# A change to a kernel

A Trainium2 kernel in raw Bass. Each change is traced through the code before it is run; then its result is given, and at the end why.

## The inputs

From the reference program:

~~~python
D_MODEL = 1024
BATCH = 1
SEQ = 512
DEPTH = 2
DEC_BATCH = 8
DEC_SEQ = 8
PAST_LEN = 2048
PAGE_SIZE = 128
N_MIXERS = 2
N_ATTN_LAYERS = (DEPTH + N_MIXERS - 1) // N_MIXERS
N_REC_LAYERS = DEPTH // N_MIXERS
N_HEADS = 16
QK_NOPE = 64
QK_ROPE = 32
V_HEAD = 64
Q_LORA = 512
KV_LORA = 256
ROPE_THETA = 10000.0
SOFTMAX_SCALE = (QK_NOPE + QK_ROPE) ** -0.5
Q_BLOCK = 128
LRU_WIDTH = D_MODEL
N_LRU_BLOCKS = 8
LRU_BLOCK = LRU_WIDTH // N_LRU_BLOCKS
LRU_C = 8.0
REC_CONV_W = 4
D_FF = 3 * D_MODEL
FFN_CONV_W = 3
EPS = 1e-6
kernel_name = "hybrid_mla_rglru_convffn_step"
~~~

The reference program's inputs, by name, type and shape:

~~~text
x_prompt: float32 [1, 512, 1024]
x_sample: float32 [8, 8, 1024]
cache_ckv: float32 [1, 160, 128, 256]
cache_krope: float32 [1, 160, 128, 32]
page_table: int32 [8, 16]
state_lru_h: float32 [1, 8, 1024]
state_lru_conv: float32 [1, 8, 3, 1024]
state_ffn_conv: float32 [2, 8, 2, 3072]
norm_mix: float32 [2, 1024]
norm_ffn: float32 [2, 1024]
attn_w_down: float32 [1, 1024, 800]
attn_g_q_lora: float32 [1, 512]
attn_w_uq: float32 [1, 512, 1536]
attn_g_kv_lora: float32 [1, 256]
attn_g_qn: float32 [1, 64]
attn_g_qr: float32 [1, 32]
attn_g_kn: float32 [1, 64]
attn_g_kr: float32 [1, 32]
attn_w_uk: float32 [1, 256, 16, 64]
attn_w_uv: float32 [1, 256, 16, 64]
attn_w_o: float32 [1, 1024, 1024]
rec_w_in: float32 [1, 1024, 2048]
rec_conv_w: float32 [1, 4, 1024]
rec_conv_b: float32 [1, 1024]
rec_w_a: float32 [1, 8, 128, 128]
rec_b_a: float32 [1, 8, 128]
rec_w_i: float32 [1, 8, 128, 128]
rec_b_i: float32 [1, 8, 128]
rec_lambda: float32 [1, 1024]
rec_w_out: float32 [1, 1024, 1024]
ffn_w_up: float32 [2, 1024, 6144]
ffn_conv_w: float32 [2, 3, 3072]
ffn_conv_b: float32 [2, 3072]
ffn_w_down: float32 [2, 3072, 1024]
~~~

## The kernel

This version passes the check below. Parts that the changes do not touch are left out, as marked.

~~~python
from contextlib import ExitStack
import concourse.bass as bass
from concourse import mybir
F32 = mybir.dt.float32
F32R = mybir.dt.float32r
I32 = mybir.dt.int32
BF16 = mybir.dt.bfloat16
ALU = mybir.AluOpType
ACT = mybir.ActivationFunctionType
AX = mybir.AxisListType
P = 128
D = 1024
DC = D // P
TP, NB, TS = 512, 8, 8
TN = NB * TS
T = TP + TN
HT = T // 2
NH, DN, DR, DV = 16, 64, 32, 64
# ... lines 19 to 25 left out
RW, FW = 4, 3
# ... lines 27 to 37 left out
UQ_CHUNK = [0, 8, 1, 2, 9, 3, 10, 4, 5, 11, 6, 7]
# ... lines 39 to 47 left out
RING, LEAD = 4, 2
R0, R1, XN, AP_ = 0, 9216, 17280, 26496
ARENA = 35136
A_UK, A_CKV, A_OT, A_V, A_QC, A_P = 0, 5120, 8576, 13184, XN, AP_
# ... lines 52 to 56 left out
def build(nc, I, O):
    with ExitStack() as ctx:
# ... lines 59 to 64 left out
        raw = sb("raw", [P, RING, 1024])
        wlo = nc.alloc_sbuf_tensor_at("wlo", [P, RING, 1024], F32R, offset=raw_at)
        whi = sb("whi", [P, RING, 1024], F32R)
# ... lines 68 to 70 left out
        arena = sb("arena", [P, ARENA])
# ... lines 72 to 96 left out
        def f32(v):
            return v.bitcast(F32)
# ... lines 99 to 114 left out
        xn_hi = area(XN, DC, T, dt=F32R)
        xn_lo = area(XN + DC * T, DC, T, dt=F32R)
# ... lines 117 to 119 left out
        w_hi, w_lo, w_lh, w_used = sem("w_hi"), sem("w_lo"), sem("w_lh"), sem("w_used")
        acc_free = [sem(f"acc_free{i}") for i in range(2)]
        block = ctx.enter_context(nc.Block())
        def load_tile(sp, t, src, it=0):
            if t >= RING:
                sp.wait_ge(w_used, t - RING + 1 + 4 * it)
            if t == UK0 + 1 + RING:
                sp.wait_ge(w_lo, UK0 + 2)
            sp.dma_start(raw[:, t % RING, :].rearrange("p (k n) -> p k n", n=P), src).then_inc(w_loaded[t % 4], 16)
        def split_hi(act, t, it=0):
            act.wait_ge(w_loaded[t % RING], loaded(t) + 16 * it)
            if t >= RING:
                act.wait_ge(w_used, t - RING + 1 + 4 * it)
            act.copy(whi[:, t % RING, :], raw[:, t % RING, :]).then_inc(w_hi, 1)
        def split_hi_half(act, t, h):
            if h == 0:
                act.wait_ge(w_loaded[t % RING], loaded(t))
                act.wait_ge(w_used, t - RING + 1)
            c = slice(512 * h, 512 * h + 512)
            ins = act.copy(whi[:, t % RING, c], raw[:, t % RING, c])
            if h:
                ins.then_inc(w_hi, 1)
        def split_lo_half(pool, t, h):
            if h == 0:
                pool.wait_ge(w_hi, t + 1)
            c = slice(512 * h, 512 * h + 512)
            ins = pool.tensor_tensor(wlo[:, t % RING, c], raw[:, t % RING, c], f32(whi[:, t % RING, c]), ALU.subtract)
            ins.then_inc(w_lo if h else w_lh, 1)
        def split_lo(pool, t, it=0):
# ... lines 149 to 154 stand in the diff
                pe.matmul(o, wh, b, start=False, stop=False, skip_group_check=resumed)
            for o, a in zip(out, xh):
                mm = pe.matmul(o, wl, a, start=False, stop=last, skip_group_check=resumed)
            return mm
        def halves(v):
            return [v[:, 0:HT], v[:, HT:T]]
        def acc(p):
            return [ps[:, 2 * p, 0:HT], ps[:, 2 * p + 1, 0:HT]]
        def tile_product(pe, t, a, xh, xl, it=0, at=0, kn=8, ready=None, part=None):
            if t:
                pe.wait_ge(w_lo, t + 1 + 4 * it)
            if a >= 2:
                pe.wait_ge(acc_free[a % 2], a // 2 + 2 * it)
            wh = whi[:, t % RING, :].rearrange("p (k n) -> p k n", n=P)
            wl = wlo[:, t % RING, :].rearrange("p (k n) -> p k n", n=P)
            both = ready or kn < 8 or part
            for h in (slice(0, 2),) if both else (slice(0, 1), slice(1, 2)):
                for k in part or range(kn):
                    if ready:
                        ready(k)
                    mm = product(pe, acc(a % 2)[h], wh[:, at + k, :], wl[:, at + k, :],
                                 halves(xh[:, k, :])[h], halves(xl[:, k, :])[h], k == 0, k == kn - 1)
            return mm
        def low_last_product(pe, t, a, xh, xl, ready=None, part=range(8), out=None, low=None):
            pe.wait_ge(w_hi, t + 1)
            if out is None:
                pe.wait_ge(acc_free[a % 2], a // 2)
            wh = whi[:, t % RING, :].rearrange("p (k n) -> p k n", n=P)
            wl = wlo[:, t % RING, :].rearrange("p (k n) -> p k n", n=P)
            out = out or acc(a % 2)
            turns = (slice(0, 2),) if ready else (slice(0, 1), slice(1, 2))
            for g in turns:
                for k in part:
                    if ready:
                        ready(k)
                    for o, h, l in zip(out[g], halves(xh[:, k, :])[g], halves(xl[:, k, :])[g]):
                        pe.matmul(o, wh[:, k, :], h, start=k == 0, stop=False)
                        pe.matmul(o, wh[:, k, :], l, start=False, stop=False)
            low = part if low is None else low
            if low:
                pe.wait_ge(w_lo, t + 1)
            for g in turns:
                for k in low:
                    for o, h in zip(out[g], halves(xh[:, k, :])[g]):
                        mm = pe.matmul(o, wl[:, k, :], h, start=False, stop=k == 7)
# ... lines 200 to 204 left out
        class Chain:
            def __init__(self, eng, s, base=0):
                self.eng, self.s, self.n = eng, s, base
            def __call__(self, ins):
                ins.then_inc(self.s, 1)
# ... lines 210 to 214 left out
        n_ln = sem("n_ln")
        n_rs = sem("n_rs")
        n_hi = sem("n_hi")
        n_lo = sem("n_lo")
# ... lines 219 to 221 left out
        def norm_high(act, i, c):
            act.activation(xn_hi[:, c, :], xT[:, c, :], ACT.Copy, scale=gain(i, c)).then_inc(n_hi, 1)
# ... lines 224 to 228 left out
        def norm_chunk_dve(dve, i, c):
            dve.wait_ge(n_hi, DC * i + c + 1)
            dve.scalar_tensor_tensor(out=xn_lo[:, c, :], in0=xT[:, c, :], scalar=gain(i, c),
                                     in1=f32(xn_hi[:, c, :]), op0=ALU.mult, op1=ALU.subtract).then_inc(n_lo, 1)
# ... lines 233 to 249 left out
        def norm_ready(pe, i):
            return lambda k: pe.wait_ge(n_lo, DC * i + k + 1)
        def add_x(dve, t, d, bank=None):
            dve.wait_ge(w_used, t + 1)
# ... lines 254 to 315 left out
        def input_sums(pe):
            pe.wait_ge(xt_ev, 3)
            for i in range(XTOK):
                n = P if i < 4 else TN
                pe.wait_ge(x_dg1, i + 1)
                mm = pe.matmul(ps[:, 6 + i // 4, (i % 4) * P:(i % 4) * P + n], ones[0:n, :], diag[0:n, i, 0:n],
                               start=True, stop=True)
            mm.then_inc(n_ss, 1)
# ... lines 324 to 331 left out
        def input_root(act):
            act.wait_ge(n_ss, 1)
            act.activation(rs[0][:, 0:TP], ps[:, 6, :], ACT.Ln, bias=EPS, scale=1.0 / D)
            act.activation(rs[0][:, TP:T], ps[:, 7, 0:TN], ACT.Ln, bias=EPS, scale=1.0 / D).then_inc(n_ln, 1)
            act.wait_ge(n_ln, 1)
# ... lines 337 to 372 left out
        d_f, d_hi, d_lo, d_ch = sem("d_f"), sem("d_hi"), sem("d_lo"), sem("d_ch")
# ... lines 374 to 387 left out
                pe.wait_ge(d_ln, 1)
            n = P if c < 6 else DR
            ones_product(pe, bank, ones[0:n, 0:n], src[0:n, :], n=n).then_inc(d_ss, 1)
        def down_add(pool, c):
            pool.wait_ge(d_sq, c + 1)
            if c in (2, 3):
# ... lines 394 to 415 stand in the diff
            pe.wait_ge(s_cst, 16)
            ones_product(pe, 6, rotm[0:DR, 0:DR], krw[0:DR, 1, :], n=DR).then_inc(kr_rot, 1)
        def rows_out(pe, a, blocks):
            pe.wait_ge(d_f, 6)
            pe.wait_ge(kr_ok, 1)
            pe.wait_ge(acc_free[a % 2], a // 2)
# ... lines 422 to 431 left out
        def down_act(act):
            for t in range(7):
                split_hi(act, t + LEAD)
# ... lines 435 to 455 left out
        def down_low(dve, c):
            dve.wait_ge(d_hi, c + 1)
            hi, lo = (cq_hi[:, c, :], cq_lo[:, c, :]) if c < 4 else (ckv_hi[:, c - 4, :], ckv_lo[:, c - 4, :])
            dve.tensor_tensor(lo, down_dst(c), f32(hi), ALU.subtract).then_inc(d_lo, 1)
        def down_evacuate(dve, t):
            dve.wait_ge(w_used, t + 1)
# ... lines 462 to 523 left out
        def load_uq(sp, t):
            sp.wait_ge(w_used, t - RING + 1)
# ... lines 526 to 535 left out
        def load_latent(sp, t, name, k):
            sp.wait_ge(w_used, t - RING + 1)
            if t - RING in (UK0, UK0 + 1):
                sp.wait_ge(w_lo, t - RING + 1)
            sp.dma_start(raw[:, t % RING, :], I[name][0, k * P:(k + 1) * P].rearrange("p h d -> p (h d)"))\
              .then_inc(w_loaded[t % RING], 16)
        def uk_high(act, k):
            t = UK0 + k
            act.wait_ge(w_loaded[t % RING], loaded(t))
            act.copy(uk[:, 0, k, 0:768], raw[:, t % RING, 0:768])
            act.copy(uk[:, 0, k, 896:1152], raw[:, t % RING, 768:1024]).then_inc(w_hi, 1)
        def uk_low(pool, k):
            t = UK0 + k
            pool.wait_ge(w_hi, t + 1)
            pool.tensor_tensor(uk[:, 1, k, 0:768], raw[:, t % RING, 0:768], f32(uk[:, 0, k, 0:768]), ALU.subtract)
            pool.tensor_tensor(uk[:, 1, k, 896:1152], raw[:, t % RING, 768:1024], f32(uk[:, 0, k, 896:1152]),
                               ALU.subtract).then_inc(w_lo, 1)
        def uk_turn(pe, k, a):
            t = UK0 + k
            pe.wait_ge(w_loaded[t % RING], loaded(t))
# ... lines 556 to 559 left out
            mm.then_inc(w_used, 1)
        def uk_turned(act, k, a):
            act.wait_ge(w_used, UK0 + k + 1)
# ... lines 563 to 583 left out
        def uq_pe(pe):
            for p in range(12):
                mm = tile_product(pe, UQ_TILE[p], UQ_ACC[p], cq_hi, cq_lo, at=4 * (p % 2), kn=4,
                                  ready=(lambda k: pe.wait_ge(d_lo, k + 1)) if p == 0 else None)
                mm.then_inc(w_used if p % 2 else u_half, 1)
# ... lines 589 to 638 left out
        def uq_evacuate(dve, p):
            a = UQ_ACC[p]
            if p % 2:
                dve.wait_ge(w_used, UQ_TILE[p] + 1)
# ... lines 643 to 648 left out
        def uq_finish(dve, p):
# ... lines 650 to 652 left out
            if c < 8:
                for k in range(2):
                    r = slice(DN * k, DN * k + DN)
                    ins = dve.scalar_tensor_tensor(out=qc[0:DN, 2 * c + k, :], in0=qraw[r, p % 2, :],
                                                   scalar=smallg[r, G_QNS:G_QNS + 1], in1=rs[p % 2][r, :],
                                                   op0=ALU.mult, op1=ALU.mult)
                ins.then_inc(u_f, 1)
# ... lines 660 to 674 left out
        def uq_place(eng, q):
            r = ROPES.index(q)
            eng.wait_ge(u_ch, 3 * r + 2)
            for k in range(4):
                part = slice(DR * k, DR * k + DR)
                ins = eng.tensor_tensor(qc[DN:DN + DR, 4 * (UQ_CHUNK[q] - 8) + k, :], qt[0][part, :], qt[1][part, :], ALU.add)
            ins.then_inc(u_ch, 1)
# ... lines 682 to 711 left out
        def value_block(pe, i):
            if i == 0:
                pe.wait_ge(w_lo, UV0 + 2)
# ... lines 715 to 745 left out
        def values_pe(pe):
# ... lines 747 to 757 left out
            pe.transpose(ps[0:n, 0, 0:P], ckv[:, 0, TP:T], ident).then_inc(w_used, 2)
            pe.transpose(ps[0:n, 0, P:2 * P], ckv[:, 1, TP:T], ident)
            pe.transpose(ps[0:n, 0, KL:KL + DR], krw_rope[:, TP:T], ident[0:DR, 0:DR]).then_inc(on_ps, 1)
# ... lines 761 to 768 left out
        def values_dve(dve):
            key_evacuate(dve, 0)
            uq_done(dve, 11)
            for odd in range(2):
                pick = lambda v: v.rearrange("p (h o) t -> p h o t", o=2)[:, :, odd, :]
                ins = dve.tensor_scalar(pick(qs[DN * odd:DN * odd + DN, :, :]), pick(qc[0:DN, :, TP:T]),
                                        smallg[0:DN, G_KN:G_KN + 1], None, ALU.mult)
            ins.then_inc(qs_ok, 1)
            value_kept(dve, dve.tensor_copy, 2, v_dve)
            value_kept(dve, dve.tensor_copy, 3, v_dve)
            for k in range(4):
                ins = dve.tensor_copy(kcat[DN:DN + DR, k, :], krw_rope[:, :])
            ins.then_inc(k_rope, 1)
# ... lines 782 to 791 left out
            for j in range(4):
                dve.wait_ge(qa_hi, j + 1)
                dve.tensor_tensor(head_turn(qabs[1], j), ps[:, QA_BANK[j], :].rearrange("p (h b t) -> p b h t", h=8, b=NB),
                                  f32(head_turn(qabs[0], j)), ALU.subtract).then_inc(qa_lo, 1)
# ... lines 796 to 820 left out
        def key_pair(pe, j):
            if j >= 1:
                pe.wait_ge(k_ln, j)
            else:
                pe.wait_ge(w_lo, UK0 + 2)
# ... lines 826 to 844 left out
        def key_norm(dve, j):
# ... lines 846 to 848 left out
            for k in range(2):
                r = slice(DN * k, DN * k + DN)
                ins = dve.scalar_tensor_tensor(out=kcat[0:DN, (2 * j + k) % 4, :], in0=kflat[j][r, :],
                                               scalar=smallg[r, G_KN:G_KN + 1], in1=rs[0][r, :],
                                               op0=ALU.mult, op1=ALU.mult)
            ins.then_inc(k_cat, 1)
# ... lines 855 to 864 left out
        def new_scores(pe, h):
            if h == 8:
                pe.wait_ge(p_nev, 1)
            pe.matmul(ps[0:TN, 7, (h % 8) * TN:(h % 8 + 1) * TN], kcat[0:96, h % 4, TP:T], qc[0:96, h, TP:T],
# ... lines 869 to 877 left out
        def attend(pe, heads):
# ... lines 879 to 881 left out
            for kb in range(4):
                for h in heads:
                    r = slice(DV * (h % 2), DV * (h % 2) + DV)
                    mm = pe.matmul(ps[r, 6, kb * P:TP], vals[:, kb, h * DV:(h + 1) * DV], pT[h % 4][:, kb, kb * P:TP],
# ... lines 886 to 937 left out
        def prompt_dve(dve):
            for u in range(UNITS + 1):
# ... lines 940 to 949 left out
                    m = (v % 4 + 1) * P
                    dve.wait_ge(p_exp, v + 1)
                    dve.reciprocal(cols[:, 8 + v % 4:9 + v % 4], cols[:, 4 + v % 4:5 + v % 4]).then_inc(p_inv, 1)
                    dve.wait_ge(p_inv, v + 1)
                    dve.tensor_scalar(pr[v % 4][:, 0:m], pr[v % 4][:, 0:m], cols[:, 8 + v % 4:9 + v % 4], None,
                                      ALU.mult).then_inc(p_ok, 1)
# ... lines 956 to 962 stand in the diff
                    if u in (32, UNITS - 1):
                        new_block(dve, 0 if u == 32 else 1)
                    if u == 32:
                        dve.memset(cpg[:, 0:PAGES, KL:KL + 1], 1.0).then_inc(s_init, 1)
            lo_dve(dve, 0, 0, 0)
            query_low(dve, 0, 0, True)
            outputs(dve, 7)
        def outputs(dve, j):
# ... lines 971 to 973 left out
            dve.tensor_copy(oT[:, j, 0:TP], ps[:, 6, :]).then_inc(p_oev, 1)
        def new_block(dve, g):
            dve.wait_ge(p_n, 8 * g + 8)
            for b in range(NB):
                ins = dve.tensor_tensor(snew[0:TN, b, g * 64:(g + 1) * 64].rearrange("p (h t) -> p h t", h=8),
                                        ps[0:TN, 7, :].rearrange("p (h b t) -> p b h t", h=8, b=NB)[:, b],
                                        nmask[:, b * TS:(b + 1) * TS].unsqueeze(1).to_broadcast([TN, 8, TS]), ALU.add)
            ins.then_inc(p_nev, 1)
# ... lines 982 to 1014 left out
        def page_load(sp, b, par, i, free):
# ... lines 1016 to 1019 left out
            elif (free and i >= 4) or i >= 8 or (par and not free):
# ... lines 1021 to 1126 left out
        def query_low(dve, b, par, first):
# ... lines 1128 to 1134 left out
            dve.tensor_tensor(qr_s[DR:2 * DR, par, :], snew[DN:DN + DR, bass.ds(b, 1), :].rearrange("p a q -> p (a q)"),
                              f32(qr_s[2 * DR:3 * DR, par, :]), ALU.subtract).then_inc(q_lo, 1)
# ... lines 1137 to 1180 left out
        def lo_dve(dve, b, par, i):
# ... lines 1182 to 1187 left out
            dve.tensor_tensor(ct_all(ct_lo, i), ps[:, 4 - i % 2, 0:n], f32(ct_all(ct_hi, i)), ALU.subtract).then_inc(t_lo, 1)
# ... lines 1189 to 1200 left out
        def group_pool(pool, b, g):
# ... lines 1202 to 1208 left out
            pool.tensor_tensor(dst, a_sb[g % 2].rearrange("p a (h t) -> p (a h) t", t=TS),
                               ssq[:, g % 2, :].unsqueeze(2).to_broadcast([P, 4 * NH, TS]), ALU.mult).then_inc(g_s1, 1)
        LO_PAGES = [3, 4, 6, 7, 14, 15]
        def sample_pool(pool):
            rope_pool(pool, 0, 0)
            for n in range(PAGES * NB):
# ... lines 1215 to 1224 left out
                if n // PAGES == LAST and n % PAGES in LO_PAGES:
# ... lines 1226 to 1228 left out
                    pool.wait_ge(w_lo, WO0 + m // 2 + 1) if m % 2 else pool.wait_ge(w_lh, m // 2 + 4)
# ... lines 1230 to 1245 left out
        def tail_dve(dve, b, par, i):
# ... lines 1247 to 1257 left out
            if 6 <= i <= 9:
# ... lines 1259 to 1261 left out
                dve.tensor_tensor(v, v, mb.unsqueeze(1).to_broadcast([P, len(PARTS[i - 6]), HQ]),
                                  ALU.subtract).then_inc(x_sub, 1)
# ... lines 1264 to 1268 left out
            if i == 15:
                dve.wait_ge(x_ct, b + 1)
                for k in range(2):
                    ins = dve.tensor_copy(ctxT[:, k, :, bass.ds(b * TS, TS)],
                                          ps[:, 7, k * P:(k + 1) * P].rearrange("p (h t) -> p h t", t=TS))
                ins.then_inc(x_cev, 1)
# ... lines 1275 to 1336 left out
        def wo_first(pe, d, ks):
            if ks[0] == 0:
                pe.wait_ge(w_lo, WO0 + d + 1)
# ... lines 1340 to 1345 left out
            wh, wl = wo_tile(d)
# ... lines 1347 to 1349 left out
        def wo_second(pe, d):
            if d >= 2:
                pe.wait_ge(acc_free[(WO0 + d) % 2], (WO0 + d + AOFF) // 2)
            wh, wl = wo_tile(d)
# ... lines 1354 to 1359 left out
        def wo_both(pe, d):
            pe.wait_ge(w_lo, WO0 + d + 1)
            pe.wait_ge(acc_free[(WO0 + d) % 2], (WO0 + d + AOFF) // 2)
            wh, wl = wo_tile(d)
# ... lines 1364 to 1370 left out
        def prompt_low(pool, c):
            pool.wait_ge(o_pl, 2 * c + 1)
            pool.tensor_tensor(o1_lo[:, c, 0:HT], oT[:, c, 0:HT], f32(o1_hi[:, c, :]), ALU.subtract).then_inc(o_pl, 1)
        def wo_add(dve, d):
            t = WO0 + d
            dve.wait_ge(w_used, t + 1)
# ... lines 1377 to 1402 left out
        def sample_dve(dve):
# ... lines 1404 to 1417 left out
            dve.tensor_copy(oT[:, :, TP:T], ps[:, 6, :].rearrange("p (c t) -> p c t", c=DC)).then_inc(o_ev, 1)
            for c in range(DC):
                dve.wait_ge(d_hi, c + 7)
                dve.tensor_tensor(o2_lo[:, c, :], oT[:, c, HT:T], f32(o2_hi[:, c, :]), ALU.subtract).then_inc(d_lo, 1)
# ... lines 1422 to 1461 left out
        def attention_out_pe(pe):
            for d in range(DC):
                (wo_second if d < 4 else wo_both)(pe, d).then_inc(w_used, 1)
        def rec_out_pe(pe):
# ... lines 1466 to 1473 left out
            low_last_product(pe, OUT0, OUT0 + AOFF, h_hi, h_lo, part=last, ready=chunk_ready).then_inc(w_used, 1)
            low_last_product(pe, OUT0 + 1, OUT0 + 1 + AOFF, h_hi, h_lo, part=last).then_inc(w_used, 1)
            low_last_product(pe, OUT0 + 2, OUT0 + 2 + AOFF, h_hi, h_lo, part=last, out=third, low=range(DC)).then_inc(w_used, 1)
            states_pe(pe)
            for d in range(3, DC):
                low_last_product(pe, OUT0 + d, OUT0 + d + AOFF, h_hi, h_lo).then_inc(w_used, 1)
# ... lines 1480 to 1490 left out
        S = {k: sem(f"f_{k}") for k in ("nat", "par", "parev", "conv", "silu", "h", "ch", "tail", "tailev", "store")}
# ... lines 1492 to 1534 left out
        def pair_sum(dve, l, t0, s, p, i):
# ... lines 1536 to 1539 left out
            if i == 0:
                dve.wait_ge(w_loaded[t % RING], loaded(t) + 16 * it)
                dve.wait_ge(w_loaded[(t + 1) % RING], loaded(t + 1) + 16 * it)
                dve.tensor_tensor(s_raw[b][:, 0, :], a21, a22, ALU.add).then_inc(f_sum, 1)
            elif i == 1:
                dve.tensor_tensor(a21, a11, a21, ALU.subtract).then_inc(f_sum, 1)
            elif i == 2:
                dve.wait_ge(f_sum, SUM0 + 4 * n + 1)
                dve.tensor_tensor(s_raw[b][:, 1, :], s_raw[b][:, 0, :], a11, ALU.subtract).then_inc(f_sum, 1)
            else:
                dve.wait_ge(f_sum, SUM0 + 4 * n + 3)
                dve.tensor_tensor(s_raw[b][:, 2, :], a12, s_raw[b][:, 1, :], ALU.subtract).then_inc(f_sum, 1)
# ... lines 1552 to 1574 left out
        def pair_low(pool, l, t0, s, p):
# ... lines 1576 to 1581 left out
            def sum_low(i):
                pool.tensor_tensor(s_lo_op[b][:, i, :], s_raw[b][:, i, :], f32(s_hi(b, i)), ALU.subtract).then_inc(f_lo, 1)
            def half_low(half, u, s_):
                pool.tensor_tensor(half(wlo, u), half(raw, u), f32(half(whi, u)), ALU.subtract).then_inc(s_, 1)
            def second_low(u):
                pool.wait_ge(w_hi, u + 1 + 4 * it)
                half_low(second_half, u, w_lo)
            pool.wait_ge(f_sum, SUM0 + 4 * n + 3)
            pool.wait_ge(w_hi, t + 1 + 4 * it)
# ... lines 1591 to 1599 left out
            pool.wait_ge(w_hi, t + 2 + 4 * it)
# ... lines 1601 to 1604 left out
        def pair_product(pe, bank, wh, wl, op, ks, first, last, resumed=True, low=None):
            wh, wl = wh.rearrange("p (k n) -> p k n", n=P), wl.rearrange("p (k n) -> p k n", n=P)
# ... lines 1607 to 1620 left out
        def eight_pe(pe, l, t0, s, p):
            t, it, n = pair_of(l, t0, s, p)
            every = range(HK)
            for i in range(2):
                u, x, y = t + i, 2 - 2 * i, 3 - 2 * i
                left, right = [first_half(v, u) for v in (whi, wlo)], [second_half(v, u) for v in (whi, wlo)]
                pe.wait_ge(w_hi, u + 1 + 4 * it)
                pe.wait_ge(acc_free[1 - i], (u + AOFF) // 2 + 2 * it)
                pair_product(pe, x, *left, B11, every, True, True, False, (w_lo, u + 1 + 4 * it)).then_inc(f_ps, 1)
# ... lines 1630 to 1632 left out
                pair_product(pe, x, *right, B22, every, False, True).then_inc(w_used, 1)
        def eight_add(dve, l, t0, s, p, norm):
            t, it, n = pair_of(l, t0, s, p)
            for i in range(2):
# ... lines 1637 to 1640 left out
                dve.wait_ge(w_used, t + i + 1 + 4 * it)
# ... lines 1642 to 1644 left out
        def pair_pe(pe, l, t0, s, p, between=None):
# ... lines 1646 to 1664 left out
            pe.wait_ge(w_hi, t + 1 + 4 * it)
# ... lines 1666 to 1681 left out
            if p == 0:
# ... lines 1683 to 1685 left out
                pair_product(pe, y, *a12, B21, late, False, True, False).then_inc(w_used, 1)
# ... lines 1687 to 1695 left out
            pe.wait_ge(w_hi, t + 2 + 4 * it)
# ... lines 1697 to 1702 left out
            if p:
                if b == 0:
                    pe.wait_ge(*acc_0)
                pair_product(pe, y, *a12, B21, every, True, True, False, a12_low).then_inc(w_used, 1)
            added(3 if apart(l, s, p) else 5 if b == 0 else 4)
            pair_product(pe, x, *a22, T4, every, False, True, True, a22_low).then_inc(w_used, 1)
        def add(dve, p, i, j, bank, sem_=None):
            v = xT[:, 2 * p + i, j * HT:(j + 1) * HT]
            ins = dve.tensor_tensor(v, v, ps[:, bank, 0:HT], ALU.add)
            if sem_:
                ins.then_inc(sem_, 1)
# ... lines 1714 to 1719 left out
        def pair_add(dve, l, t0, s, p, norm):
# ... lines 1721 to 1742 left out
            def right():
                dve.wait_ge(w_used, t + 1 + 4 * it)
# ... lines 1745 to 1769 left out
            dve.wait_ge(w_used, t + 2 + 4 * it)
# ... lines 1771 to 1804 left out
        def ffn_pe(pe, l, t0, i):
            def up(s, r, first):
                for j in range(2):
                    t = t0 + 2 * j
                    it = s * 6 + r
                    tile_product(pe, t, t + AOFF, xn_hi, xn_lo, it,
                                 ready=norm_ready(pe, i) if first and j == 0 else None).then_inc(w_used, 1)
# ... lines 1812 to 1818 left out
                    tile_product(pe, t + 1, t + AOFF + 1, xn_hi, xn_lo, it).then_inc(w_used, 1)
# ... lines 1820 to 1924 left out
        def ffn_dve(dve, l, t0, nxt):
# ... lines 1926 to 1931 left out
            def up(s, r):
                R = (l * THIRDS + s) * 4 + r
                for j in range(2):
# ... lines 1935 to 1943 left out
                    dve.wait_ge(w_used, t + 1 + 4 * it)
# ... lines 1945 to 1953 left out
                    dve.wait_ge(w_used, t + 2 + 4 * it)
# ... lines 1955 to 1969 left out
            def first_operands(R, r):
                hi, rw, lo = t_hi_op[:, r, :, :], t_raw[r], t_lo_op[r]
                dve.tensor_tensor(rw[:, T1, :], hf[:, 0, HT:T], hf[:, 0, 0:HT], ALU.subtract).then_inc(f_raw, 1)
# ... lines 1973 to 1975 left out
                dve.tensor_tensor(lo[:, T1, :], rw[:, T1, :], f32(hi[:, T1, :]), ALU.subtract).then_inc(S["h"], 1)
            def second_operands(s, R, r):
                hi, rw, lo = t_hi_op[:, r, :, :], t_raw[r], t_lo_op[r]
                dve.tensor_tensor(rw[:, T3, :], hf[:, 1, HT:T], hf[:, 0, HT:T], ALU.subtract).then_inc(f_raw, 1)
# ... lines 1980 to 1982 left out
                dve.tensor_tensor(rw[:, T4, :], hf[:, 1, 0:HT], rw[:, T2, :], ALU.subtract).then_inc(f_raw, 1)
# ... lines 1984 to 1986 left out
                dve.tensor_tensor(lo[:, B21:B22 + 1, :], hf[:, 1, :].rearrange("p (a n) -> p a n", a=2),
                                  f32(hi[:, B21:B22 + 1, :]), ALU.subtract).then_inc(S["h"], 1)
                dve.wait_ge(f_cast, 4 * R + 4)
                dve.tensor_tensor(lo[:, T3:T4 + 1, :], rw[:, T3:T4 + 1, :], f32(hi[:, T3:T4 + 1, :]),
                                  ALU.subtract).then_inc(S["h"], 1)
# ... lines 1992 to 2030 left out
        XP = RW - 1
        XW = TP + XP
        XS = XP + TS
        XB = XW + NB * XS
        XC = XB - XP
        xrb = area(R1, 2, XB)
# ... lines 2037 to 2044 left out
        mm_ = [rs[2], area(A_P + 5120, T)]
        HL = (1 + NB) * (1 + XP)
        hl = area(A_P, DC, HL)
# ... lines 2048 to 2053 left out
        r_c1, r_sc, r_q = sem("r_c1"), sem("r_sc"), sem("r_q")
        r_conv, r_hi, r_lo, r_ga, r_gi, r_ta, r_ti, r_a, r_m, r_y, r_ge, r_yh, r_yl = (
            sem("r_conv"), sem("r_hi"), sem("r_lo"), sem("r_ga"), sem("r_gi"), sem("r_ta"), sem("r_ti"),
            sem("r_a"), sem("r_m"), sem("r_y"), sem("r_ge"), sem("r_yh"),
            sem("r_yl"))
# ... lines 2059 to 2082 left out
        def xr_t(n):
            return REC0 + (2 * n - 1 if n else 0)
        def gb_t(n):
            return REC0 + (2 * n + 2 if n < DC - 1 else 2 * n + 1)
# ... lines 2087 to 2099 left out
        def rec_gates(pe, n):
# ... lines 2101 to 2104 left out
            for g, (bank, free) in enumerate(gates):
                if n >= 1:
                    pe.wait_ge(free, n)
                for i, h in enumerate(halves(xch[:, n % 2, :])):
# ... lines 2109 to 2111 left out
            for g, (bank, free) in enumerate(gates):
                for i, l in enumerate(halves(xcl[:, n % 2, :])):
                    mm = pe.matmul(ps[:, bank + i, 0:HT], gw[:, g, 0, n, :], l, start=False, stop=True)
                mm.then_inc((r_ga, r_gi)[g], 1)
        def rec_pe(pe):
            for n in range(DC + 1):
                if n < DC:
                    t = xr_t(n)
                    low_last_product(pe, t, t + AOFF, xn_hi, xn_lo, ready=norm_ready(pe, 2) if n == 0 else None)\
                        .then_inc(w_used, 1)
# ... lines 2122 to 2124 left out
                if n == 1:
                    pe.wait_ge(n_ln, 3)
                if n > 1:
                    rec_gates(pe, n - 1)
                t = gb_t(n - 1)
                low_last_product(pe, t, t + AOFF, xn_hi, xn_lo).then_inc(w_used, 1)
# ... lines 2131 to 2134 left out
        def rec_gates_act(act, n):
# ... lines 2136 to 2140 left out
            if n >= 2:
                act.wait_ge(r_sc, n - 1)
# ... lines 2143 to 2151 left out
            act.activation(mm_[n % 2], aa[n % 2], ACT.Square).then_inc(r_a, 1)
# ... lines 2153 to 2155 left out
        def rec_cast(act, n):
            act.wait_ge(r_conv, n + 1)
            src, dst = prompt_new(xcv[:, n % 2, :], 0), xch[:, n % 2, :]
            act.copy(dst[:, 0:TP], src[0])
            act.copy(dst[:, TP:T].rearrange("p (b t) -> p b t", t=TS), src[1]).then_inc(r_hi, 1)
        def rec_act(act):
            for n in range(DC + 3):
                if n < DC:
                    split_hi(act, xr_t(n) + LEAD)
# ... lines 2165 to 2169 left out
                if n % 2 and n >= 3:
                    for m in rec_pair(n - 3):
                        t = gb_t(m)
# ... lines 2173 to 2177 left out
                if n == DC + 1:
                    split_hi(act, OUT0 + LEAD)
                if 1 <= n <= DC:
                    split_hi(act, gb_t(n - 1) + LEAD)
                if n < DC:
                    t = xr_t(n)
                    act.wait_ge(acc_free[t % 2], (t + AOFF) // 2 + 1)
                    if n >= 2:
                        act.wait_ge(r_lo, n - 1)
# ... lines 2187 to 2192 stand in the diff
                    rec_gates_act(act, n - 1)
                if n < DC - 1:
                    rec_cast(act, n)
                if n % 2 == 0 and 2 <= n <= DC:
                    for m in rec_pair(n - 2):
                        act.wait_ge(r_m, m + 1)
                        act.activation(mm_[m % 2], mm_[m % 2], ACT.Sqrt, scale=-1.0).then_inc(r_q, 1)
        def rec_new(v):
            return v[:, TP:T].rearrange("p (b t) -> p b t", t=TS)
        def rec_conv(dve, n, ch):
            t = xr_t(n)
            buf, out = xrb[:, n % 2, :], xcv[:, n % 2, 0:XC]
            if n >= 2:
                dve.wait_ge(r_conv, n - 1)
            ch(dve.tensor_copy(buf[:, XW:XB].rearrange("p (b t) -> p b t", t=XS)[:, :, 0:XP],
                               rpar[:, n, R_CS:R_CS + NB * XP].rearrange("p (b w) -> p b w", b=NB)))
# ... lines 2209 to 2217 stand in the diff
                                               scalar=rpar[:, n, R_CW + k:R_CW + k + 1], in1=out,
                                               op0=ALU.mult, op1=ALU.add)
                if k < RW - 1:
                    ch(ins)
            ins.then_inc(r_conv, 1)
        def rec_input(dve, n):
# ... lines 2224 to 2226 left out
            dve.scalar_tensor_tensor(out=v[:, 0:TP], in0=v[:, 0:TP], scalar=1.0, in1=xp_, op0=ALU.add, op1=ALU.mult)
            dve.scalar_tensor_tensor(out=rec_new(v), in0=rec_new(v), scalar=1.0, in1=xs_, op0=ALU.add, op1=ALU.mult)
            dve.wait_ge(r_a, 2 * n + 2)
            dve.scalar_tensor_tensor(out=mm_[n % 2], in0=mm_[n % 2], scalar=1.0, in1=th, op0=ALU.add,
                                     op1=ALU.mult).then_inc(r_m, 1)
        def rec_scan(dve, n, ch):
            a, v, m = aa[n % 2], ri[n % 2], mm_[n % 2]
            dve.wait_ge(r_q, n + 1)
            ch(dve.scalar_tensor_tensor(out=v, in0=v, scalar=0.5, in1=m, op0=ALU.mult, op1=ALU.mult))
            a0, b0 = rec_new(a)[:, :, 0:1], rec_new(v)[:, :, 0:1]
            h0 = rpar[:, n, R_H:R_H + NB].unsqueeze(2)
            ch(dve.tensor_tensor(cols[:, 16:24].unsqueeze(2), a0, h0, ALU.mult))
# ... lines 2239 to 2244 stand in the diff
        def rec_branch(dve, n):
            t = gb_t(n)
            dve.wait_ge(w_used, t + 1)
# ... lines 2248 to 2253 stand in the diff
        def rec_low(eng, n):
            eng.wait_ge(r_yh, n + 1)
            eng.tensor_tensor(h_lo[:, n, :], yh[:, n % 2, :], f32(h_hi[:, n, :]), ALU.subtract).then_inc(r_yl, 1)
        def rec_dve(dve, ch):
            ch(dve.memset(xrb[:, :, 0:XP], 0.0))
            dve.wait_ge(n_rs, 3)
            for n in range(DC + 2):
# ... lines 2261 to 2263 left out
                    rec_conv(dve, n, ch)
                if n % 2 and n >= 3:
                    for m in rec_pair(n - 3):
                        rec_scan(dve, m, ch)
                if n < DC - 1:
# ... lines 2269 to 2274 stand in the diff
                    for m in range(DC - 4, DC - 2):
# ... lines 2276 to 2288 stand in the diff
                    pool.wait_ge(r_m, DC)
                if n < DC:
                    pool.wait_ge(r_hi, n + 1)
                    src, hi, lo = prompt_new(xcv[:, n % 2, :], 0), f32(xch[:, n % 2, :]), xcl[:, n % 2, :]
# ... lines 2293 to 2299 stand in the diff
        def gw_pool(pool):
            for g in range(2):
                pool.wait_ge(res_h, g + 1)
                pool.tensor_tensor(gw[:, g, 1, :, :].rearrange("p a b -> p (a b)"), gw_raw[:, g, :],
                                   f32(gw[:, g, 0, :, :]).rearrange("p a b -> p (a b)"), ALU.subtract)\
                    .then_inc(res_l, 1)
        def states_pe(pe):
            for c in range(DC):
                mm = pe.transpose(ps[0:HL, 6 + c // 4, (c % 4) * P:(c % 4 + 1) * P], hl[:, c, :], ident)
            mm.then_inc(rp_ps, 1)
        def states_dve(dve):
            dve.wait_ge(rp_ps, 2)
            dve.tensor_copy(hn[0:HL, :].rearrange("p (a b) -> p a b", a=2), ps[0:HL, 6:8, :]).then_inc(rp_ev, 1)
        def rec_store(sp):
# ... lines 2314 to 2316 left out
            sp.dma_start(O["lru_conv_prompt"][0, 0], hn[1 + NB:1 + NB + XP, :]).then_inc(s_onat, 16)
            for w in range(XP):
                row = 1 + NB + XP + w * NB
# ... lines 2320 to 2432 left out
        def _(pool):
            pool.wait_ge(w_hi, 1)
            for c in range(0, 1024, 256):
                pool.tensor_tensor(wlo[:, 0, c:c + 256], raw[:, 0, c:c + 256], f32(whi[:, 0, c:c + 256]), ALU.subtract)\
                    .then_inc(w_lh if c < 768 else w_lo, 1)
            for t in range(1, UK0):
                split_lo(pool, t)
                if t - LEAD in (1, 2, 3, 5):
                    down_add(pool, t - LEAD)
            for k in range(2):
                uk_low(pool, k)
            for t in range(UQ_TILE[11], WO0):
                split_lo(pool, t)
            pool.wait_ge(w_lo, WO0)
# ... lines 2447 to 2449 left out
            split_lo(pool, WO0 + 3)
            for d in range(DC):
                if d >= 4 - LEAD:
                    split_lo(pool, WO0 + d + LEAD)
# ... lines 2454 to 2457 left out
            ffn_pool(pool, 1, FFN1, None)
        @block.scalar
        def _(act):
            for i in (1, 3):
                load_x(act, i)
            act.preload_act_table_set("natural_log_exp_and_others")
# ... lines 2464 to 2475 stand in the diff
            uq_act(act)
            values_act(act)
            prompt_act(act)
            sample_act(act)
            proj_act(act, WO0, 1, WO0 + 3)
            ffn_act(act, 0, FFN0, 1, 2)
            rec_act(act)
            proj_act(act, OUT0, 3, OUT0 + LEAD)
# ... lines 2484 to 2521 left out
_OUTS = [("y_prompt", (1, TP, D)), ("y_sample", (NB, TS, D)), ("ckv_prompt", (1, 1, TP, KL)),
         ("krope_prompt", (1, 1, TP, DR)), ("ckv_sample", (1, NB, TS, KL)), ("krope_sample", (1, NB, TS, DR)),
# ... lines 2524 to 2526 left out
def constants():
# ... lines 2528 to 2540 left out
    ok = (j[:, None] // TS == j[None, :] // TS) & (j[:, None] <= j[None, :])
    c[:TN, C_NM:C_NM + TN] = np.where(ok, 0.0, NEG)
    pos = np.concatenate([np.arange(TP), PAGES * PAGE + np.arange(TN) % TS]).astype(np.float32)
# ... lines 2544 to 2554 left out
    arrays, I, O = {}, {}, {}
# ... lines 2556 to 2558 left out
        I[name] = nc.dram_tensor(f"in_{name}", a.shape, _mybir.dt.from_np(a.dtype), kind="ExternalInput").ap()
# ... lines 2560 to 2564 left out
~~~

## The check

Each version is built for the chip and then run in the instruction-level simulator with its race detector on. The run must end, and the outputs must be finite and agree with the reference within bounds. A version can fail by a data race, a semaphore race, a deadlock, NaN or inf, wrong values, a read of memory that it has not written, or a refusal by the build. The simulator fills memory that was never written with NaN and refuses most reads of bytes that still belong to an earlier tile.

## Change 1, to the kernel above

~~~diff
--- before.py
+++ after.py
@@ -149,6 +149,11 @@
             pool.wait_ge(w_hi, t + 1 + 4 * it)
             pool.tensor_tensor(wlo[:, t % RING, :], raw[:, t % RING, :], f32(whi[:, t % RING, :]),
                                ALU.subtract).then_inc(w_lo, 1)
+        def split_lo_twice(pool, t):
+            pool.wait_ge(w_hi, t + 1)
+            for c in (slice(0, 512), slice(512, 1024)):
+                ins = pool.tensor_tensor(wlo[:, t % RING, c], raw[:, t % RING, c], f32(whi[:, t % RING, c]), ALU.subtract)
+            ins.then_inc(w_lo, 1)
         def product(pe, out, wh, wl, xh, xl, first, last, resumed=False):
             for o, a, b in zip(out, xh, xl):
                 pe.matmul(o, wh, a, start=first, stop=False, skip_group_check=resumed)
@@ -394,22 +399,40 @@
                 pool.wait_ge(d_ac, c - 1)
             acc_ = rs[1] if c < 4 else rs[2]
             pool.tensor_tensor(acc_, acc_, d_square[c], ALU.add).then_inc(d_ac, 1)
+        def first_tiles(pe):
+            wh = [whi[:, t, :].rearrange("p (k n) -> p k n", n=P) for t in range(2)]
+            wl = [wlo[:, t, :].rearrange("p (k n) -> p k n", n=P) for t in range(2)]
+            pe.wait_ge(w_hi, 2)
+            for k in range(DC):
+                pe.wait_ge(n_hi, k + 1)
+                for t in range(2):
+                    for o, h in zip(acc(t), halves(xn_hi[:, k, :])):
+                        pe.matmul(o, wh[t][:, k, :], h, start=k == 0, stop=False)
+                if k == 3:
+                    input_sums(pe)
+            for t in range(2):
+                for k in range(DC):
+                    if t == 0 and k % 2 == 0 and k < 6:
+                        pe.wait_ge(w_lh, k // 2 + 1)
+                    elif t == 1 or k == 6:
+                        pe.wait_ge(w_lo, t + 1)
+                    for o, h in zip(acc(t), halves(xn_hi[:, k, :])):
+                        pe.matmul(o, wl[t][:, k, :], h, start=False, stop=False)
+            for t in range(2):
+                for k in range(DC):
+                    pe.wait_ge(n_lo, k + 1)
+                    for o, l in zip(acc(t), halves(xn_lo[:, k, :])):
+                        mm = pe.matmul(o, wh[t][:, k, :], l, start=False, stop=k == DC - 1)
+                mm.then_inc(w_used, 1)
         def down_pe(pe):
             pe.wait_ge(rp_ev, 1)
             pe.wait_ge(xt_ev, XTOK)
-            for t in range(7):
-                tile_product(pe, t, t, xn_hi, xn_lo, ready=first_ready(pe) if t == 0 else None).then_inc(w_used, 1)
-                if t == 0:
-                    input_sums(pe)
-                if t == 1:
-                    pe.wait_ge(n_ln, 1)
+            first_tiles(pe)
+            pe.wait_ge(n_ln, 1)
+            for t in range(2, 7):
+                tile_product(pe, t, t, xn_hi, xn_lo).then_inc(w_used, 1)
                 if t in (4, 6):
                     down_sum(pe, t - 1)
-        def first_ready(pe):
-            def ready(k):
-                pe.wait_ge(w_lh, k // 2 + 1) if k < 6 else pe.wait_ge(w_lo, 1)
-                pe.wait_ge(n_lo, k + 1)
-            return ready
         def key_rotate(pe):
             pe.wait_ge(kr_n, 1)
             pe.wait_ge(d_ln, 3)
@@ -956,7 +979,7 @@
                 if u < UNITS:
                     if u % 8 == 1 and h // 2 < 7:
                         key_evacuate(dve, h // 2 + 1)
-                    if u % 8 == 4 and h // 2 < 7:
+                    if (u == 5 or u % 8 == 4 and u > 4) and h // 2 < 7:
                         key_norm(dve, h // 2 + 1)
                     if u % 8 == 7 and u >= 15:
                         outputs(dve, u // 8 - 1)
@@ -2187,6 +2210,9 @@
                         act.wait_ge(r_m, n - 1)
                     act.activation(xcv[:, n % 2, 0:XC], xrb[:, n % 2, 0:XC], ACT.Identity,
                                    bias=rpar[:, n, R_CB:R_CB + 1], scale=rpar[:, n, R_CW:R_CW + 1]).then_inc(r_c1, 1)
+                    act.copy(hl[:, n, 1 + NB:1 + NB + XP], xrb[:, n % 2, TP:XW])
+                    act.copy(hl[:, n, 1 + NB + XP:HL].rearrange("p (w b) -> p b w", b=NB),
+                             xrb[:, n % 2, XW:XB].rearrange("p (b t) -> p b t", t=XS)[:, :, TS:XS])
                 if n == DC - 1:
                     rec_cast(act, n)
                 if 1 <= n <= DC:
@@ -2209,9 +2235,6 @@
             dve.wait_ge(w_used, t + 1)
             gate_out(dve, t % 2, buf, XP, XS).then_inc(acc_free[t % 2], 1)
             dve.wait_ge(acc_free[t % 2], (t + AOFF) // 2 + 1)
-            dve.tensor_copy(hl[:, n, 1 + NB:1 + NB + XP], buf[:, TP:XW])
-            dve.tensor_copy(hl[:, n, 1 + NB + XP:HL].rearrange("p (w b) -> p b w", b=NB),
-                            buf[:, XW:XB].rearrange("p (b t) -> p b t", t=XS)[:, :, TS:XS])
             dve.wait_ge(r_c1, n + 1)
             for k in range(1, RW):
                 ins = dve.scalar_tensor_tensor(out=out, in0=buf[:, k:k + XC],
@@ -2239,6 +2262,8 @@
             ch(dve.tensor_tensor(b0, b0, cols[:, 16:24].unsqueeze(2), ALU.add))
             ch(dve.memset(a0, 0.0))
             dve.tensor_tensor_scan(m, a, v, 0.0, ALU.mult, ALU.add).then_inc(r_sc, 1)
+        def rec_states(dve, n):
+            m = mm_[n % 2]
             dve.wait_ge(r_sc, n + 1)
             dve.tensor_copy(hl[:, n, 0:1], m[:, TP - 1:TP])
             dve.tensor_copy(hl[:, n, 1:1 + NB].unsqueeze(2), rec_new(m)[:, :, TS - 1:TS])
@@ -2248,6 +2273,7 @@
             dve.tensor_tensor(two(gl[:, n % 2, :]), pair(t % 2), two(rs[0]), ALU.mult).then_inc(acc_free[t % 2], 1)
         def rec_join(dve, n):
             dve.wait_ge(r_ge, n + 1)
+            dve.wait_ge(r_sc, n + 1)
             if n >= 2:
                 dve.wait_ge(r_yl, n - 1)
             dve.tensor_tensor(yh[:, n % 2, :], mm_[n % 2], gl[:, n % 2, :], ALU.mult).then_inc(r_y, 1)
@@ -2269,6 +2295,8 @@
                     rec_conv(dve, n, ch)
                 if n % 2 and n >= 3:
                     for m in rec_pair(n - 3):
+                        if n <= DC:
+                            rec_states(dve, m)
                         rec_join(dve, m)
                 if n == DC:
                     dve.wait_ge(r_yl, DC - 4)
@@ -2276,13 +2304,15 @@
                         rec_low(dve, m)
                 if 1 <= n <= DC:
                     rec_input(dve, n - 1)
+            for m in range(DC - 2, DC):
+                rec_states(dve, m)
             dve.wait_ge(r_yl, DC - 2)
             for m in range(DC - 2, DC):
                 rec_low(dve, m)
         def rec_pool(pool):
             for n in range(DC + 1):
                 if n < DC:
-                    split_lo(pool, xr_t(n) + LEAD)
+                    split_lo_twice(pool, xr_t(n) + LEAD)
                 if n == 0:
                     gw_pool(pool)
                 if n == DC:
@@ -2293,7 +2323,7 @@
                     pool.tensor_tensor(lo[:, 0:TP], src[0], hi[:, 0:TP], ALU.subtract)
                     pool.tensor_tensor(rec_new(lo), src[1], rec_new(hi), ALU.subtract).then_inc(r_lo, 1)
                 if 1 <= n <= DC:
-                    split_lo(pool, gb_t(n - 1) + LEAD)
+                    split_lo_twice(pool, gb_t(n - 1) + LEAD)
                 if n % 2 == 0 and 4 <= n < DC:
                     for m in rec_pair(n - 4):
                         rec_low(pool, m)
@@ -2464,12 +2494,11 @@
             load_rows(act)
             input_squares(act)
             split_hi(act, 0)
+            split_hi(act, 1)
             act.wait_ge(rp_ev, 1)
             act.wait_ge(xt_ev, XTOK)
             for c in range(DC):
                 norm_high(act, 0, c)
-                if c == 4:
-                    split_hi(act, 1)
             input_root(act)
             down_act(act)
             decay_act(act)
~~~

### Trace

**1. The hunks, in order.**
- `split_lo_twice`: new Pool helper that writes `wlo` slot `t % RING` in two 512-column halves, with one `w_lo` increment.
- `first_tiles`: PE runs weight tiles 0 and 1 together in `acc(0)` (banks 0, 1) and `acc(1)` (banks 2, 3). `input_sums` (banks 6, 7) moves inside it. It uses `w_hi`, `n_hi`, `w_lh`, `w_lo`, `n_lo`, `w_used`. `first_ready` is removed.
- Prompt loop: the first `key_norm` moves from u=4 to u=5.
- `rec_act`: two ACT copies from `xrb` into `hl[:, n, 9:36]`, removed from DVE's `rec_conv`.
- `rec_scan` is split. `rec_states` takes the `r_sc` wait and the state copies into `hl[:, n, 0:9]`; `rec_join` gains an `r_sc` wait.
- `rec_dve`: `rec_states` is called before each join for n ≤ 8, and after the loop for chunks 6 and 7.
- `rec_pool`: both splits use `split_lo_twice`.
- ACT stream: `split_hi(act, 1)` moves ahead of the norm.

**2. `split_lo_twice`.** `wlo` lies at `offset=raw_at`, so it overwrites `raw` in place. Could the first half destroy input of the second? Columns 0:512 and 512:1024 are disjoint, and each half subtracts at its own positions. ACT's reads of `raw` end before `pool.wait_ge(w_hi, t + 1)` passes. Does one increment cover both halves? By the Trainium skill's GPSIMD page each core finishes its share of one instruction before starting the next, and completion needs all eight, so the second half's completion covers the first. Neither half reads the other's output, so that page's cross-core warning does not apply. Count per tile: 1, as before. Closed.

**3. `first_tiles`, weights.** `w_hi >= 2` comes from `split_hi(act, 0)` and `split_hi(act, 1)`, both now ahead of the norm. Each needs only its `w_loaded`; tiles below RING skip the `w_used` wait in both `load_tile` and `split_hi`. `norm_high` does not depend on PE's later work, so there is no cycle there.
Low parts of tile 0: the Pool block increments `w_lh` for c = 0, 256, 512 and `w_lo` for 768. One 256-column quarter is two k-blocks. PE waits `w_lh` 1, 2, 3 at k = 0, 2, 4 and `w_lo` 1 at k = 6. At odd k below 6 the `elif` is false for t=0, and the earlier wait covers the quarter; k = 7 is covered by k = 6. Tile 1 waits `w_lo` 2, from `split_lo(pool, 1)`, whose `w_hi` 2 is met. Closed.

**4. `first_tiles`, activations and sums.** High products wait `n_hi, k + 1`, signalled by the `norm_high` that writes `xn_hi[:, k]`. Low activations wait `n_lo, k + 1`. Terms are wh·h, wl·h and wh·l over all eight k, the same three as `product`. `start` is set only at k=0 of the high pass, once per bank. Could two open groups clear each other? The skill's PSUM page confines a start flag's clearing to the 2 KiB bank of the output; the halves sit in four banks, and `input_sums` starts only in 6 and 7. Each output is 288 columns, below 512. `stop` falls on k=7 of the last pass.
Would the early `input_sums` block? It waits `xt_ev` 3, already covered by `xt_ev, XTOK`, and `x_dg1` up to 5. The producer of `x_dg1` is left out. Formerly PE reached it only after all `n_lo`; the printed `n_lo` producer waits only on `n_hi`, which ACT supplies without PE's later work. Nothing printed makes that producer wait for the removed tile order. No cycle is shown.
Banks 6 and 7 are read by `input_root` after `n_ss`; PE waits `n_ln` 1 before tile 2, as it formerly did after tile 1.

**5. `w_used` and accumulators.** Tile 0's increment rides its last wh·l matmul, tile 1's likewise. MATMULs complete in program order, so increment 1 covers all earlier reads of slot 0 (low weights included). Tile 2 uses accumulator 0 behind `acc_free[0] >= 1`, which follows `down_evacuate(dve, 0)` and its `w_used` 1. ACT's `split_hi(4)` needs `w_used` 1 and comes after `input_root`, which needs only `n_ss`. Pool's tile 4 needs `w_hi` 5, but tiles 0 and 1 need no more than `w_lo` 2. Closed.

**6. `key_norm`.** Precedence: `u == 5 or (u % 8 == 4 and u > 4)`. The definition of h is left out; if a head spans four units, as `(v % 4 + 1) * P` suggests, h is 1 at both u=4 and u=5, giving `key_norm(1)`, then u=12 gives `key_norm(2)`. It writes `kcat` slots (2·1) % 4 = 2 and 3, needed by head 2, first at u=8. Exactly one call per j remains, so `k_cat` counts hold. A one-unit delay leaves units 6 and 7 as slack; no printed wait crosses it.

**7. ACT copies into `hl`: source ready?** They follow `act.wait_ge(acc_free[t % 2], (t + AOFF) // 2 + 1)`, the increment of `gate_out` that the removed DVE copies also waited for. Columns 512:515 are the last prompt inputs, and 8:11 of each 11-wide sample group the last sample inputs. Shapes: 36 − 12 = 24 = 3·8, matching [P, 8, 3]. Both sides are SBUF on ScalarE, which is legal. Older users of the `A_P` bytes: `acc_free` follows the same `w_used` wait on DVE, so ACT's write comes after all that DVE's write came after. DVE's own part, `hl[:, n, 0:9]`, is disjoint.

**8. ACT copies: source overwritten?** The copies come after the `r_c1` increment, so `r_c1` does not cover them. Can `gate_out` of n+2 refill `xrb[:, n % 2]` early? DVE in iteration n+1 runs `rec_input(n)`, with `dve.wait_ge(r_a, 2 * n + 2)`. That Square increment comes from `rec_gates_act(act, n)` in ACT iteration n+1, behind the iteration-n copies on ACT's strict FIFO. `rec_conv(n+2)` follows on DVE. For n=0: `r_a` 2 precedes `rec_conv(2)`. For n=5: `r_a` 12 precedes `rec_conv(7)`. Chunks 6 and 7 are not refilled. Ordered.

**9. `rec_states` and joins.** With pairs (0,1), (2,3), (4,5), (6,7) at n = 3, 5, 7, 9, the in-loop calls cover 0 to 5 and the tail covers 6, 7: every chunk once. Each waits `r_sc, n + 1` before reading the scan's `m`; `rec_join` has the same wait now that `rec_scan` lacks it. `scan(1)` follows `scan(0)` without that wait, but uses the other parity of `aa`, `ri`, `mm_`, and `cols` is separated by `ch`.
Could ACT's next Square overwrite `mm_` before the deferred state copies? `rec_join(m)` reads the same `mm_`, so any guard releasing that buffer on `r_y` also covers `rec_states(m)`, issued before it; the guard lies in left-out lines. Chunks 6 and 7 have no later Square in the recurrence.

**10. Reader of `hl`.** `states_pe` runs after the first three output tiles' products, which use `h_lo`. DVE's tail runs states 6 and 7 before `rec_low` 6 and 7, which raise `r_yl`. ACT's copies precede the casts behind `r_yh`, on which `rec_low` waits. A PE that waits for the last `h_lo` thus sees all of `hl`; that wait itself is in left-out lines.

**11. Weighing.** No printed line yields a fault. The riskiest new access is ACT's late read of `xrb`, closed by `dve.wait_ge(r_a, 2 * n + 2)`. Among what remains are the unseen `x_dg1` producer and the unseen guard on `mm_`. The forecast is a pass.

Verdict before the run: it passes the check (chance of passing: 86 in 100).

### Result

The version passed the check. It also gave the right result on a Trainium2 chip.

## Why change 1 passed

A near version failed with a data race:

~~~text
RaceCondition: Single-core race (core 0)
READ(arena) without proper synchronization with prior op WRITE(arena) which is DVE instruction #1473, but this READ is only synchronized with DVE instructions through #1472.
Prior Instruction I-10889 : DVE TensorScalarPtr wait:S[d_ch]>=76 out=[dt.float32@arena_set+31616:[[35136, 128], [1, 576]]] in=[dt.float32@arena_set+26784:[[35136, 128], [1, 576]], 0, dt.float32@arena_set+15664:[[35136, 128], [1, 576]]] op0=AluOpType.mult reverse0=False op1=AluOpType.add reverse1=False apply_transpose=False is_tensor_scalar_addr=False is_scalar_tensor_tensor=True is_tensor_tensor_scan=True negate_second_output=False  update:S[r_sc]++1
[cut]
~~~

From that version to this one:

~~~diff
--- before.py
+++ after.py
@@ -2274,4 +2274,5 @@
         def rec_join(dve, n):
             dve.wait_ge(r_ge, n + 1)
+            dve.wait_ge(r_sc, n + 1)
             if n >= 2:
                 dve.wait_ge(r_yl, n - 1)
~~~

The easiest place to break is `rec_join` after `rec_scan` lost its tail. The old scan ended with `dve.wait_ge(r_sc, n + 1)` and the state copies; that wait now sits in `rec_states`. For chunks 0 to 5, `rec_states(dve, m)` stands just before `rec_join(dve, m)` and supplies it. At n = 9, `if n <= DC` is false, and the states of chunks 6 and 7 come only after the loop. There no `rec_states` stands before the join, and for chunk 7 its own new wait alone orders its read of `mm_` behind the scan.

The near version lacks exactly that line. The scan it names writes arena offset 31616, which is `A_P + 5120` = 26496 + 5120, so `mm_[1]`: an odd chunk. It waits `d_ch` >= 76 and signals only `r_sc`. Scans 6 and 7 run before joins 6 and 7. Scan 7's chained waits leave DVE known complete up to the instruction before it, #1472, which covers scan 6 but not scan 7. The unordered reader is likely `rec_join` of chunk 7; the message does not name it.

The deciding rule is that DVE order alone does not make a read see an earlier DVE write. The message shows it, and the Trainium skill's VectorE page says the pipeline drain does not make a same-engine read-after-write safe.

The trace in hindsight. The forecast was right. Step 9 decided it: every chunk gets one `rec_states`, and `rec_join` carries the wait that `rec_scan` lost. It did not add that only chunk 7 depends on the join's own wait (scan 7's chained waits already cover scan 6), and step 11 ranked the ACT read of `xrb` as riskier. Steps 4, 9 and 10 leaned on left-out lines (the `x_dg1` producer, the guard on `mm_`, the wait before `states_pe`), and step 6 guessed four units per head. The pass settles these for the checker, and the chip run gave the right result.

To carry over. When a wait moves out of a producer into a helper that is called later on some trips, check every reader on the trips where the helper has not yet run, including readers on the same Vector queue.
